# A change to a kernel

A Trainium2 kernel in raw Bass. Each change is traced through the code before it is run; then its result is given, and at the end why.

## The inputs

From the reference program:

~~~python
D_MODEL = 1024
BATCH = 1
SEQ = 256
DEPTH = 2
GRID_W = 64
CTX_LEN = 256
N_MIXERS = 4
Q_BLOCK = 128
ROPE_THETA = 10000.0
NORM_EPS = 1e-6
CONV_WIDTH = 31
CONV_PAD = CONV_WIDTH // 2
GQA_HEADS = 16
GQA_KV_HEADS = 4
GQA_GROUP = GQA_HEADS // GQA_KV_HEADS
GQA_HEAD_DIM = D_MODEL // GQA_HEADS
POOL_WINDOWS = (2, 4, 8, 16)
POOL_GROUP = D_MODEL // len(POOL_WINDOWS)
MLA_HEADS = 16
MLA_NOPE = 64
MLA_ROPE = 32
MLA_V = 64
MLA_QK = MLA_NOPE + MLA_ROPE
MLA_Q_LORA = 768
MLA_KV_LORA = 256
D_FF = 4 * D_MODEL
N_CONV = (DEPTH + 3) // N_MIXERS
N_GQA = (DEPTH + 2) // N_MIXERS
N_POOL = (DEPTH + 1) // N_MIXERS
N_MLA = DEPTH // N_MIXERS
MEM_LEN = 256
EPS = 1e-6
N_NORMS = 8
D_FF_2 = 2816
RW_HEADS = 8
RW_HEAD_DIM = 64
RW_WIDTH = RW_HEADS * RW_HEAD_DIM
RW_DECAY_RANK = 64
RW_AAA_RANK = 64
RW_GATE_RANK = 128
RW_LN_EPS = 64e-5
RW_SIZES = (RW_WIDTH, RW_WIDTH, RW_WIDTH, RW_DECAY_RANK, RW_AAA_RANK, RW_GATE_RANK)
RT_HEADS = 4
RT_KEY_DIM = 128
RT_VAL_DIM = 128
def setup_inputs(seed=0):
    out = dict(first_inputs(seed))
    for name, value in second_inputs(seed + 1).items():
        if name != "x":
            out[name + "_2"] = value
    return out
def setup_inputs(seed=0):
    import zlib
    import numpy as np
    out = dict(_drawn_inputs(seed))
    spreads = {}
    factors = {'conv_b_dw': 3.282,
     'conv_ln_b': 5.32,
     'gqa_q_norm': 8.0,
     'gqa_k_norm': 8.0,
     'rw_ln_g_2': 4.845,
     'rw_ln_b_2': 4.373,
     'rt_gn_g_2': 3.887,
     'rt_gn_b_2': 3.958,
     'dsa_q_norm_g_2': 6.167,
     'dsa_kv_norm_g_2': 8.0,
     'sc_conv_b_2': 48.675}
    for name, (base, spread) in spreads.items():
        noise = np.random.default_rng([zlib.crc32(name.encode()), seed]).standard_normal(out[name].shape)
        drawn = base * np.exp(spread * noise) if base else spread * noise
        out[name] = __import__('jax').numpy.asarray(drawn.astype(out[name].dtype))
    for name, factor in factors.items():
        out[name] = (out[name] * factor).astype(out[name].dtype)
    return out
~~~

## The kernel

This version passes the check below. Parts that the changes do not touch are left out, as marked.

~~~python
from contextlib import ExitStack, contextmanager
import numpy as np
import concourse.bass as bass
from concourse import mybir
F32 = mybir.dt.float32
F32R = mybir.dt.float32r
ACT = mybir.ActivationFunctionType
ALU = mybir.AluOpType
AX = mybir.AxisListType.X
P = 128
T = 256
D = 1024
KT = D // P
RING = 4
WHOLE = 3
HALVES = 3
# ... lines 17 to 25 left out
GROUP_PANELS = 2 * KT
# ... lines 27 to 51 left out
    at, n = {}, 0
    for name, width in table:
        at[name] = (n, width)
# ... lines 55 to 58 left out
def first_stream():
    mods, splits = "m" * GROUP_PANELS, "s" * (2 * KT)
# ... lines 61 to 66 left out
SPLIT_AT = [n for n, kind in enumerate(FIRST) if kind == "s"]
# ... lines 68 to 131 left out
    split = iter(np.concatenate([np.stack([pw1[:KT], pw1[KT:]], 1).reshape(-1, P, D), k_panels(a["conv_w_pw2"][0])]))
# ... lines 133 to 179 left out
def vector_columns(a):
    two = lambda v: np.concatenate([v[0], v[0]])
# ... lines 182 to 199 left out
        self.key, self.eng, self.plan, self.n = key, eng, plan, 0
    def step(self, ins, name=None):
        self.n += 1
        if name is not None:
            self.plan[self.key, name] = self.n
    def base(self, name):
        self.plan[self.key, name] = self.n
# ... lines 207 to 212 left out
def build(nc, const, vec, xs, mem, weights, out, plan):
    with ExitStack() as ctx:
# ... lines 215 to 222 left out
        split = sb("HS2", 28 + 2 * KT * T + 4 * T + 108, dt=F32R)
# ... lines 224 to 227 left out
        X = sb("X", KT, 2 * T)
        H = sb("H", KT, 2 * T)
        RS = sb("RS", 2, 2 * T)
        MOD = sb("MOD", 96, 2)
        GS = sb("GS", 4, KT, 2)
        small = sb("small", 64)
        ROOTS = small[:, 48:52]
        with ExitStack() as convolution:
            HID = convolution.enter_context(nc.sbuf_tensor("HID", [P, 11, 2, 2 * T], F32R))
            CH = convolution.enter_context(nc.sbuf_tensor("CH", [P, 2, KT, 2 * T], F32R))
        arena = sb("arena", 22528)
        ps = ctx.enter_context(nc.psum_tensor("ps", [P, 8, 512], F32))
        full = [sem(f"panel_full{s}") for s in range(RING)]
        natives_done = sem("natives_done")
        lowers_ready = sem("lowers_ready")
        uppers_ready = sem("uppers_ready")
        splits_used = sem("splits_used")
        x_restored = sem("x_restored")
        pe_done, act_done, dve_done, pool_done = (sem(f"{k}_done") for k in ("pe", "act", "dve", "pool"))
        sems = {"pe": pe_done, "act": act_done, "dve": dve_done, "pool": pool_done, "native": natives_done,
                "split": splits_used}
        def at(key, name):
            return plan.get((key, name), 1)
# ... lines 251 to 282 left out
        LAT = slice(T, 2 * T)
        ACC = lambda k: ps[:, 4 + k // 2, (k % 2) * T:(k % 2 + 1) * T]
# ... lines 285 to 305 left out
        QR, QS, QN = area(10240, 32), area(10272, 32), area(10304, 32)
# ... lines 307 to 309 left out
        PR = area(10240, 3, 2 * T)
        PT = area(11776, 2, 2 * T)
        SBI = area(12800, 2, T)
        AS = area(13312, 64, 4)
# ... lines 314 to 316 left out
        HG = sb("HG", 4, KT)
        ROOT8, DG = RS[:, 0, 0:8], RS[:, 1, :]
        ROOT_BANK = (2, 3)
        by_half = ps[:, 2:4, 0:T]
        half_gain = lambda half: lambda k: HG[:, half, k:k + 1]
# ... lines 322 to 327 stand in the diff
        RV, RG, RO, RP = area(5120, 2, 512), Y[:, 0:4, :], Y[:, 4:8, :], area(8192, 2, 512)
        used_up, _ = CON_AT["gqa_cos"]
        GSQ, GRR = area(9216, 2, 512), con[:, used_up:used_up + 1024].rearrange("p (q t) -> p q t", q=2)
        KA1 = small[:, 52:56]
        KK_BANK = (7, 5)
# ... lines 333 to 339 left out
        AT, BT, KTM, VT = area(8192, 2, 512), area(9216, 2, 512), area(10240, 2, 512), area(14848, 2, 512)
        PC = small[:, 16:32].rearrange("p (m c) -> p m c", m=4)
        MK, AL = area(16384, 16, 4, 64), area(20480, 2, 16, 64)
# ... lines 343 to 346 left out
        CHUNKS = (slice(0, 64), slice(64, P))
# ... lines 348 to 363 left out
        AS2 = AS.rearrange("p (n x) e -> p n x e", x=2)
        XA_UNITS = [(h, t, 2) for h in range(4) for t in range(2)]
        DSA_ORDER = [(2 * m + x, t) for m in range(4) for t in range(2) for x in range(2)]
        stored = HID[:, :, :, :].rearrange("p a b c -> p (a b c)")
        YU = HS2[:, 1, :, :]
# ... lines 369 to 374 stand in the diff
        @block.sync
        def _(sp):
            sp.dma_start(vecs[:, :], vec).then_inc(inputs_in[1], 16)
            sp.dma_start(con[:, 0:CON_HEAD], const[:, 0:CON_HEAD]).then_inc(inputs_in[0], 16)
            total = plan.get(("panel", "total"), RING)
            for n in range(total):
                if n >= RING:
                    native, split = freed(n - RING)
                    if native:
                        sp.wait_ge(natives_done, native)
# ... lines 385 to 392 left out
        def _(pe):
# ... lines 394 to 396 left out
            def panel(i=None, back=0):
                n = NATIVE_AT[natives[0]] if natives[0] < len(NATIVE_AT) else panels[0]
                panels[0] += 1
                natives[0] += 1
                slot, value = n % RING, 16 * (n // RING + 1)
                pe.wait_ge(full[slot], value if i is None else 16 * (TURN // RING) * i + value)
                return ring[:, slot, :]
            def used(ins, name=None):
                ins.then_inc(natives_done, 1)
                if name is not None:
                    plan["native", name] = natives[0]
# ... lines 408 to 410 left out
            def feature_tile(dst, rhs, w, per_k=None, first=True, name=None):
# ... lines 412 to 415 left out
                used(ins, name)
# ... lines 417 to 425 left out
            splits = [0]
            def split_panel(i=None):
                slot = splits[0] % HALVES
                panels[0] += 1
                splits[0] += 1
                pe.wait_ge(lowers_ready, splits[0] if i is None else splits[0] + i * TURN)
                return WS[:, slot, 0, :], WS[:, slot, 1, :]
            def three_products(dst, w, cut, upper, lower, first, last):
                pe.matmul(dst, w[0][:, cut], upper, start=first, stop=False, skip_group_check=True)
                pe.matmul(dst, w[0][:, cut], lower, start=False, stop=False, skip_group_check=True)
                return pe.matmul(dst, w[1][:, cut], upper, start=False, stop=last, skip_group_check=True)
# ... lines 437 to 457 left out
            def split_section(tag, size):
                plan["panel", tag], plan["split", tag] = panels[0], splits[0]
                sections.append((panels[0], size))
# ... lines 461 to 469 left out
            def hidden_loop(tag, tiles, kinds):
# ... lines 471 to 475 left out
                def up(t, i=None):
                    if i is not None or t >= 2:
                        value = d0 + steps * (t - 2) + read
# ... lines 479 to 485 left out
                def down(t, i=None):
                    value = d0 + steps * t + steps
# ... lines 488 to 667 left out
            def queries(u):
                if u >= 4:
                    pe.wait_ge(act_done, at("act", f"kq_raw{u - 4}"))
                for q in range(2):
                    split_tile(ps[:, KQ_BANK[u], q * T:(q + 1) * T], f"kq{u}", q == 0, lambda half, k: CH[:, half, k, LAT])
                    if u == KEYS and q == 0:
                        key_sum(0)
                        key_sum(1)
            def value_rows(n):
                w = split_panel()
                for k in range(4 * n, 4 * n + 4):
                    cut = slice(k % 4 * T, k % 4 * T + T)
# ... lines 680 to 685 left out
                ins.then_inc(splits_used, 1)
                plan["split", "gv"] = splits[0]
            split_section("gqa", GQA_PANELS)
            first_two((ps[:, 0, :], ps[:, 1, :]), (True, True), "gqa", conv_halves)
            plan["split", "kq0"], plan["split", "kq1"] = splits[0], splits[0]
            queries(2)
            queries(3)
            query_sums(2)
            kq_rotated(0)
            queries(4)
            query_sums(3)
            kq_rotated(1)
            queries(5)
# ... lines 699 to 704 left out
            kq_rotated(4)
            value_rows(1)
            kq_rotated(5)
            pe.wait_ge(act_done, at("act", "kq_rms1"))
            for k in range(KT):
# ... lines 710 to 726 stand in the diff
                        if w >= 2:
                            pe.wait_ge(act_done, at("act", f"{tag}_pt{w - 2}"))
                        nl = units[w][2]
                        for l in range(nl):
                            ins = pe.transpose(ps[:, 4 + w % 2, l * P:(l + 1) * P],
                                               PR[:, w % 3, l * P:(l + 1) * P], ident)
                        s.step(ins.then_inc(pe_done, 1), f"{tag}_t{w}")
                    w = u - 3
                    if w >= 0:
                        if w >= 4 and w % 2 == 0:
                            pe.wait_ge(dve_done, at("dve", f"{tag}_o{w - 3}"))
                        pe.wait_ge(act_done, at("act", f"{tag}_pt{w}"))
                        nl = units[w][2]
                        for l in range(nl):
                            ins = pe.matmul(out_of(w), value(w, l), PT[:, w % 2, l * P:(l + 1) * P],
                                            start=(l == 0), stop=(l == nl - 1), skip_group_check=True)
                        s.step(ins.then_inc(pe_done, 1), f"{tag}_pv{w}")
            def paired_attention():
                n = len(GQA_PAIRS)
                for p in range(n + 3):
                    if p < n:
# ... lines 748 to 753 left out
                        for x in range(2):
                            rows = slice(64 * x, 64 * x + 64)
# ... lines 756 to 798 left out
            def row_products(tag, tiles, src, wait, first=0, last=None):
                for r in range(first, last or tiles):
                    w = panel()
                    pe.wait_ge(*after(*wait(r)))
                    for k in range(KT):
                        ins = pe.matmul(ACC(k), w[:, k * P:(k + 1) * P], src(r), start=(r == 0 and k % 2 == 0),
                                        stop=(r == tiles - 1), skip_group_check=True)
                        if r == tiles - 1 and k in (1, 3, 5):
                            s.step(ins.then_inc(pe_done, 1), f"{tag}.acc{k // 2}")
                    used(ins, f"{tag}_out{r}")
# ... lines 809 to 821 left out
            def out_tiles(tag, wait):
                order = [*range(4, KT), *range(4)]
                for j in range(KT):
# ... lines 825 to 827 left out
                    if j >= WHOLE:
# ... lines 829 to 832 left out
                        ins.then_inc(splits_used, 1)
# ... lines 834 to 852 left out
            def sums_pre(tag):
                pe.wait_ge(dve_done, at("dve", f"{tag}_f2"))
                for j in range(2):
                    ins = pe.matmul(ps[:, 2, 0:T], ones, HL(j), start=(j == 0), stop=(j == 1), skip_group_check=True)
                s.step(ins.then_inc(pe_done, 1), tag + "_sum")
            def pair(bank, name, first=None):
                if first:
                    first_two((ps[:, bank, 0:T], ps[:, bank, T:2 * T]), (True, False), first, sums=True)
                    plan["split", name] = splits[0]
# ... lines 862 to 864 left out
            def split_rows(bank, n, name):
                w = split_panel()
                for k in (2 * n, 2 * n + 1):
                    cut = slice(k % 2 * 512, k % 2 * 512 + 512)
# ... lines 869 to 874 left out
                ins.then_inc(splits_used, 1)
                plan["split", name] = splits[0]
            def memory_pair(tag, i, bank, part=range(2)):
                for x in part:
                    w = panel()
# ... lines 880 to 888 left out
                    used(ins, f"{tag}_kv{i}")
# ... lines 890 to 892 left out
            def token_roots(tag):
                pe.wait_ge(dve_done, at("dve", tag + "_inv"))
                for t in range(2):
                    ins = pe.matmul(ps[:, 3, 2 * t:2 * t + 2], RS[:, 1, t * P:(t + 1) * P], ident[:, 0:2], start=(t == 0),
                                    stop=True, skip_group_check=True)
# ... lines 898 to 920 stand in the diff
                    pe.wait_ge(*after(*ready(q)))
                    s.step(pe.matmul(ps[:, bank + q, :], what, buf[:, 2 * q:2 * q + 2, :], start=True, stop=True).then_inc(pe_done, 1), f"{tag}_mean{q}")
            def group_squares(tag, what, sq):
                for q in range(2):
                    pe.wait_ge(act_done, at("act", f"{tag}_sq{q}"))
                    s.step(pe.matmul(ps[:, 2 + q, :], what, sq[:, q, :], start=True, stop=True).then_inc(pe_done, 1), f"{tag}_var{q}")
            ffn("f0")
            split_section("m0", M0_PANELS)
# ... lines 929 to 1110 left out
            def s_products(ch):
                t, lo = ch // 2, 64 * (ch % 2)
                for m in range(4):
                    for first in (True, False):
                        for x in range(2):
                            h, kl = 2 * m + x, 64 * x
                            cut = slice(h * 64, (h + 1) * 64)
                            keys = (BT if first else KTM)[lo:lo + 64, t, cut]
# ... lines 1119 to 1267 left out
        def _(act):
# ... lines 1269 to 1282 left out
            def mod_norm(tag, layer, which, segs, wait, last, shift=True, square=True, before=None):
# ... lines 1284 to 1289 left out
                for k in range(KT if shift else 0):
                    for g in segs:
                        act.wait_ge(dve_done, at("dve", f"{tag}g{k}_{g}"))
                        m = layer * 48 + 24 * which + k
                        ins = act.activation(H[:, k, g * T:(g + 1) * T], H[:, k, g * T:(g + 1) * T], ACT.Identity,
                                             bias=MOD[:, m, g:g + 1])
                        s.step(ins.then_inc(act_done, 1), f"{tag}h{k}" if g == segs[-1] else None)
            def upper(tag, n, i=None):
                split = at("split", tag) + n
                panel = SPLIT_AT[split] if split < len(SPLIT_AT) else at("panel", tag) + n
                value = 16 * (panel // RING + 1)
                act.wait_ge(full[panel % RING], value if i is None else value + i * 16 * (TURN // RING))
                if i is not None or split >= HALVES:
                    used = split - HALVES + 1
                    act.wait_ge(splits_used, used if i is None else used + i * TURN)
                act.copy(WS[:, split % HALVES, 0, :], ring[:, panel % RING, :]).then_inc(uppers_ready, 1)
# ... lines 1306 to 1321 left out
            def hidden_act(tag, tiles, kinds, func, nxt=None):
# ... lines 1323 to 1327 left out
                def step_(t, i=None):
                    if kinds == 1:
                        used = q0 + after_up(t, kinds) + 1
# ... lines 1331 to 1374 left out
            for k in range(KT):
                act.wait_ge(dve_done, at("dve", f"n0_x{k}"))
                for g in range(2):
                    part = slice(g * T, (g + 1) * T)
                    s.step(act.activation(CH[:, 0, k, part], H[:, k, part], ACT.Identity, bias=MOD[:, k, g:g + 1],
                                          scale=GS[:, 0, k, g:g + 1]).then_inc(act_done, 1), f"pw1_u{k}")
# ... lines 1381 to 1436 left out
            for k in range(KT):
                for g in range(2):
                    part = slice(g * T, (g + 1) * T)
                    act.wait_ge(dve_done, at("dve", f"n1g{k}_{g}"))
                    s.step(act.activation(CH[:, 0, k, part], H[:, k, part], ACT.Identity, bias=mlp_shift(0, g)(k)).then_inc(act_done, 1),
# ... lines 1442 to 1445 left out
            for p, (kind, t) in enumerate(MLP0):
                if kind == "up":
                    act.wait_ge(splits_used, at("split", "mlp0") + max(p + 1, 2))
# ... lines 1449 to 1460 left out
            for k in range(KT):
                for g in range(2):
                    part = slice(g * T, (g + 1) * T)
                    act.wait_ge(dve_done, at("dve", f"n2g{k}_{g}"))
                    s.step(act.activation(CH[:, 0, k, part], H[:, k, part], ACT.Identity, bias=MOD[:, 48 + k, g:g + 1]).then_inc(act_done, 1),
                           f"gqa_u{k}")
            def kq_rms(u):
                act.wait_ge(pe_done, at("pe", f"kq_sum{u}"))
                s.step(act.activation(KQR[:, u % 2, :], ps[:, 2 + u % 2, :], ACT.Sqrt, bias=eps6, scale=1.0 / 64).then_inc(act_done, 1),
# ... lines 1470 to 1475 left out
            for u in range(UNITS):
                if u >= KEYS:
                    upper("gqa", 2 * u + 1)
                act.wait_ge(splits_used, at("split", f"kq{u}"))
# ... lines 1480 to 1483 left out
                s.step(act.activation(KQ[:, u, :], got, ACT.Identity, scale=v("gqa_q") if u >= KEYS else 1.0).then_inc(act_done, 1), f"kq_raw{u}")
# ... lines 1485 to 1488 left out
                if KEYS <= u < UNITS - 1:
                    upper("gqa", 2 * u + 2)
# ... lines 1491 to 1496 left out
            s.step(act.activation(QR, ps[:, 2, 0:32], ACT.Sqrt, bias=eps6, scale=1.0 / 64).then_inc(act_done, 1), "q_rms")
            act.wait_ge(splits_used, at("split", "gv"))
            for q in range(2):
                s.step(act.copy(GV[:, 2 * q:2 * q + 2, :], ps[:, 4 + q, :].rearrange("p (t c) -> p t c", t=2)).then_inc(act_done, 1), "gv")
            act.wait_ge(pe_done, at("pe", "memsum"))
            s.step(act.activation(RS[:, 0, 0:T], ps[:, 3, 0:T], ACT.Sqrt, bias=eps6, scale=1.0 / D).then_inc(act_done, 1), "memrms")
            def attention(tag, units, scale):
                for u in range(len(units) + 1):
                    if u < len(units):
                        L = units[u][2] * P
# ... lines 1507 to 1513 stand in the diff
                pt(tag, units, len(units) - 1)
            def pt(tag, units, w):
                L = units[w][2] * P
                act.wait_ge(pe_done, at("pe", f"{tag}_t{w}"))
                if w >= 2:
                    act.wait_ge(pe_done, at("pe", f"{tag}_pv{w - 2}"))
                s.step(act.copy(PT[:, w % 2, 0:L], ps[:, 4 + w % 2, 0:L]).then_inc(act_done, 1), f"{tag}_pt{w}")
            n_pairs = len(GQA_PAIRS)
            for p in range(n_pairs + 3):
                w = p - 2
                if 0 <= w < n_pairs:
# ... lines 1525 to 1527 left out
                    for x in range(2):
                        s.step(act.copy(PT2[:, w % 2, x, :], ps[:, 4 + x, :]).then_inc(act_done, 1), f"gqa_pt{w}")
                if p < n_pairs:
                    act.wait_ge(dve_done, at("dve", f"gqa_max{p}"))
                    for x in range(2):
                        s.step(act.activation(PR2[:, p % 3, x, :], ps[:, 2 * (p % 2) + x, :], ACT.Exp, bias=AS2[:, p, x, 0:1],
                                              scale=QS[:, 2 * p + x:2 * p + x + 1], accum_out=AS2[:, p, x, 1:2]).then_inc(act_done, 1), f"gqa_exp{p}")
            def output_upper(j):
                if j < KT - WHOLE:
                    upper("wo", j)
                elif j < KT - 1:
                    upper("mlp1", j - KT + WHOLE)
            for b in range(4):
                act.wait_ge(dve_done, at("dve", f"gqa_o{4 * b + 3}"))
                s.step(act.copy(HS2[:, 0, 2 * b:2 * b + 2, :], GO[:, 2 * b:2 * b + 2, :]).then_inc(act_done, 1), f"go_high{b}")
            squares("n3", lambda k: X[:, k, LAT], lambda k: H[:, k, LAT], KT, ("dve", "wo_{}"), output_upper)
            upper("mlp1", 2)
# ... lines 1545 to 1549 left out
            def scaled(tag, k):
                s.step(act.activation(TMP[:, k, :], ACC(k), ACT.Identity, scale=POST_GAIN[tag](k)).then_inc(act_done, 1), f"{tag}_s{k}")
            def post_norm(tag, ready, nxt=None, last=False, cast=()):
                for b in range(4):
                    for n in cast if b == 2 else ():
                        upper(tag + "_out", n)
                    act.wait_ge(*after(*ready(b)))
                    s.step(act.activation(H[:, 2 * b:2 * b + 2, LAT], ps[:, 4 + b, :].rearrange("p (k t) -> p k t", k=2),
                                          ACT.Square).then_inc(act_done, 1), f"{tag}sq{b}")
                for k in range(4 if last else 0):
                    scaled(tag, k)
                if nxt:
                    upper(nxt, 2)
                rms(tag, T, D)
                for k in range(4, KT if last else 4):
                    scaled(tag, k)
            def square_pair(tag, b):
                s.step(act.activation(H[:, 2 * b:2 * b + 2, LAT], X[:, 2 * b:2 * b + 2, LAT], ACT.Square).then_inc(act_done, 1), f"{tag}_sq{b}")
            def root(tag):
                if tag == "f0":
                    act.wait_ge(pe_done, at("pe", tag + "_sum"))
                    ins = act.activation(RS[:, 1, 0:T], ps[:, 2, 0:T], ACT.Sqrt, bias=eps6, scale=1.0 / D)
# ... lines 1572 to 1575 left out
            def pre_norm(tag, gain, wait, first=False):
                for k in range(KT):
                    act.wait_ge(*after(*wait(k)))
                    s.step(act.activation(HS2[:, 0, k, :], XL(k), ACT.Identity, scale=gain(k)).then_inc(act_done, 1), f"{tag}_u{k}")
                    if k % 2:
                        square_pair(tag, k // 2)
                if first:
                    upper(tag, 2)
# ... lines 1584 to 1589 left out
            def ffn(tag, which, wait, nxt=None):
                pre_norm(tag, gain_of(which), wait, tag == "f0")
                hidden_act(tag, FF2_TILES, 2, ACT.Silu, nxt)
                post_norm(tag, lambda b: ("pe", f"{tag}.acc{b}") if b < 3 else ("split", tag + ".last"), nxt, tag == "f3")
            def memory_out(tag, i, bank):
                if i < 2:
                    evacuate(f"{tag}_kv{i}", "native", XK[:, 2 * i:2 * i + 2, :], ps[:, bank, :].rearrange("p (x t) -> p x t", x=2))
                else:
                    half = slice((2 * i - 4) * P, (2 * i - 2) * P)
                    evacuate(f"{tag}_kv{i}", "native", XV[:, :, half].rearrange("p t (x c) -> p t x c", x=2),
                             ps[:, bank, :].rearrange("p (x t c) -> p t x c", x=2, t=2))
            def xattn(tag, which, wait, nxt):
                for k in range(KT):
                    act.wait_ge(*after(*wait(k)))
                    s.step(act.activation(XG[:, k, :], XL(k), ACT.Identity, scale=gain_of(which - 1)(k)).then_inc(act_done, 1), f"{tag}_g{k}")
                for b in range(4):
                    square_pair(tag, b)
                memory_out(tag, 3, 3)
# ... lines 1608 to 1616 stand in the diff
                    s.step(act.activation(sq[:, q, :], buf[:, 2 * q:2 * q + 2, :], ACT.Square).then_inc(act_done, 1), f"{tag}_sq{q}")
            def group_roots(tag, rr, n, eps):
                for q in range(2):
                    act.wait_ge(pe_done, at("pe", f"{tag}_var{q}"))
                    s.step(act.activation(rr[:, q, :], ps[:, 2 + q, :], ACT.Sqrt, bias=eps, scale=1.0 / n).then_inc(act_done, 1), f"{tag}_rms{q}")
# ... lines 1622 to 1628 left out
            act.wait_ge(splits_used, at("split", "rt_v"))
            for t in range(2):
                s.step(act.activation(RV[:, t, :], ps[:, 4 + t, :], ACT.Identity, scale=ROOTS[:, 2 * t:2 * t + 1]).then_inc(act_done, 1), "rt_v")
# ... lines 1632 to 1647 left out
            for m in range(4):
                s.step(act.activation(AA[:, m * T:(m + 1) * T], ps[:, 2 + m // 2, (m % 2) * T:(m % 2 + 1) * T],
                                      ACT.Sigmoid, bias=v("a0", m)).then_inc(act_done, 1))
            for m in range(4):
                s.step(act.activation(LW[:, m * T:(m + 1) * T], ps[:, m // 2, (m % 2) * T:(m % 2 + 1) * T], ACT.Sigmoid,
                                      bias=v("w0", m)).then_inc(act_done, 1), "rw_sig")
            act.wait_ge(act_done, s.n)
            for m in range(4):
                s.step(act.activation(KP[:, m * T:(m + 1) * T], AA[:, m * T:(m + 1) * T], ACT.Identity, scale=v("k_a", m),
                                      bias=KA1[:, m:m + 1]).then_inc(act_done, 1), "rw_kp")
            s.step(act.activation(EN, LW, ACT.Copy, scale=-float(np.exp(-0.5))).then_inc(act_done, 1), "rw_decay")
            act.activation(small[:, 1:2], eps6, ACT.Sqrt)
            act.wait_ge(natives_done, at("native", "rw_low"))
            for q in range(2):
                s.step(act.copy(RWG[:, 2 * q:2 * q + 2, :], ps[:, 4 + q, :].rearrange("p (m t) -> p m t", m=2)).then_inc(act_done, 1), "rw_g")
# ... lines 1663 to 1670 left out
            s.step(act.activation(EP, LC, ACT.Exp).then_inc(act_done, 1), "rw_ep")
            act.wait_ge(dve_done, at("dve", "rw_excl"))
            s.step(act.activation(EN, LC, ACT.Exp, scale=-1.0).then_inc(act_done, 1), "rw_en")
            s.step(act.activation(EX, EX, ACT.Exp).then_inc(act_done, 1), "rw_ex")
            act.wait_ge(dve_done, at("dve", "rw_rkp"))
            for m in range(4):
                s.step(act.activation(LW[:, m * T:(m + 1) * T], LW[:, m * T:(m + 1) * T], ACT.Identity,
                                      scale=v("r_k", m)).then_inc(act_done, 1), "rw_rk")
# ... lines 1679 to 1731 left out
            s.step(act.activation(WI, ps[:, 3, T:T + 16].rearrange("p (t h) -> p t h", t=2), ACT.Copy,
                                  scale=512 ** -0.5).then_inc(act_done, 1), "ds_w")
# ... lines 1734 to 1774 left out
        def _(dve):
# ... lines 1776 to 1809 left out
            def lower(tag, n, i=None):
                split = at("split", tag) + n
                panel = SPLIT_AT[split] if split < len(SPLIT_AT) else at("panel", tag) + n
                dve.wait_ge(uppers_ready, split + 1 if i is None else split + 1 + i * TURN)
                dve.tensor_tensor(WS[:, split % HALVES, 1, :], ring[:, panel % RING, :],
                                  WS[:, split % HALVES, 0, :].bitcast(F32), ALU.subtract).then_inc(lowers_ready, 1)
# ... lines 1816 to 1833 left out
            two = lambda ap: ap.rearrange("p (m t) -> p m t", m=2)
            wide = lambda ap: ap.unsqueeze(1).to_broadcast([P, 2, T])
            both = lambda r: wide(RS[:, r, 0:T])
# ... lines 1837 to 1846 left out
            def hidden_dve(tag, tiles, kinds, nxt=None, held_x=None):
# ... lines 1848 to 1852 left out
                def step_(t, i=None):
# ... lines 1854 to 1860 left out
                    if kinds == 2:
# ... lines 1862 to 1868 left out
                        if i is not None or t >= 2:
                            used = q0 + per * (t - 1) + kinds
# ... lines 1871 to 1873 left out
                    if kinds == 1 and (i is not None or t >= 2):
                        used = q0 + per * (t - 1) + kinds
# ... lines 1876 to 1911 left out
            def mod_add(g):
                dve.wait_ge(pe_done, at("pe", f"mod_turned{g}"))
                turned = ps[:, 7, 32 * g:32 * g + 32].rearrange("p (m c x) -> p c m x", m=4, c=4)
                bias = v("b_mod", 16 * g, 16).rearrange("p (c m) -> p c m", c=4).unsqueeze(3).to_broadcast([P, 4, 4, 2])
# ... lines 1916 to 1929 left out
            for k in range(KT):
                for g in range(2):
                    part = slice(g * T, (g + 1) * T)
# ... lines 1933 to 2021 left out
            for k in range(KT):
                dve.wait_ge(act_done, at("act", f"mlp0_u{k}"))
                for g in range(2):
                    part = slice(g * T, (g + 1) * T)
                    s.step(dve.scalar_tensor_tensor(out=CH[:, 1, k, part], in0=H[:, k, part], scalar=mod(0, 3, k, g),
                                                    in1=CH[:, 0, k, part].bitcast(F32), op0=ALU.add,
                                                    op1=ALU.subtract).then_inc(dve_done, 1), f"mlp0_l{k}")
            for p, (kind, t) in enumerate(MLP0):
                got = ps[:, TILE_BANK[p % 4], :]
                if kind == "up":
# ... lines 2032 to 2038 left out
                    s.step(dve.tensor_tensor(HID[:, slot, 1, :], RELU2[:, t % 2, :], HID[:, slot, 0, :].bitcast(F32),
                                             ALU.subtract).then_inc(dve_done, 1), f"mlp0_h{t}")
                else:
                    dve.wait_ge(splits_used, at("split", "mlp0") + p + 1)
# ... lines 2043 to 2051 left out
            lower("gqa", 2)
            mod_norm("n2", 2, (0, 1))
            for k in range(KT):
                dve.wait_ge(act_done, at("act", f"gqa_u{k}"))
                for g in range(2):
                    part = slice(g * T, (g + 1) * T)
                    s.step(dve.scalar_tensor_tensor(out=CH[:, 1, k, part], in0=H[:, k, part], scalar=mod(1, 0, k, g),
                                                    in1=CH[:, 0, k, part].bitcast(F32), op0=ALU.add,
                                                    op1=ALU.subtract).then_inc(dve_done, 1), f"gqa_l{k}")
# ... lines 2061 to 2080 left out
            lower("gqa", 7)
            kq_rotated(0)
            lower("gqa", 8)
# ... lines 2084 to 2086 left out
            lower("gqa", 11)
            kq_rotated(3)
            kq_rotated(4)
            dve.wait_ge(act_done, at("act", "q_rms"))
            s.step(dve.reciprocal(QR, QR).then_inc(dve_done, 1))
            dve.wait_ge(dve_done, s.n)
# ... lines 2093 to 2104 stand in the diff
                    if 1 <= u <= len(units):
                        w = u - 1
                        L = units[w][2] * P
                        dve.wait_ge(act_done, at("act", f"{tag}_exp{w}"))
                        s.step(dve.reciprocal(AS[:, w % 64, 3:4], AS[:, w % 64, 1:2]).then_inc(dve_done, 1))
                        dve.wait_ge(dve_done, s.n)
                        s.step(dve.tensor_scalar(PR[:, w % 3, 0:L], PR[:, w % 3, 0:L], AS[:, w % 64, 3:4], None,
                                                 ALU.mult).then_inc(dve_done, 1), f"{tag}_p{w}")
                    w = u - 3
                    if w >= 0 and w % 2:
                        dve.wait_ge(pe_done, at("pe", f"{tag}_pv{w}"))
                        s.step(dve.tensor_copy(out_dst(w), out_src(w)).then_inc(dve_done, 1), f"{tag}_o{w}")
# ... lines 2117 to 2124 left out
            for p in range(n_pairs + 4):
                mem_norm(p)
                if p < n_pairs:
                    dve.wait_ge(pe_done, at("pe", f"gqa_s{p}"))
                    for x in range(2):
                        s.step(dve.reduce_max(AS2[:, p, x, 2:3], ps[:, 2 * (p % 2) + x, :], AX).then_inc(dve_done, 1))
# ... lines 2131 to 2145 left out
            for b in range(4):
                dve.wait_ge(act_done, at("act", f"go_high{b}"))
                two_heads = slice(2 * b, 2 * b + 2)
                s.step(dve.tensor_tensor(HS2[:, 1, two_heads, :], GO[:, two_heads, :], HS2[:, 0, two_heads, :].bitcast(F32),
                                         ALU.subtract).then_inc(dve_done, 1), "go_low")
# ... lines 2151 to 2155 left out
            for j in range(KT):
                if j < WHOLE:
                    output_lower(j)
                dve.wait_ge(*after("native" if j < WHOLE else "split", f"wo_{j}"))
# ... lines 2160 to 2191 left out
            def lower_inputs(tag, gain, k0, k1, folds=(0, 5)):
                for k in range(k0, k1):
# ... lines 2194 to 2196 left out
                    s.step(dve.scalar_tensor_tensor(out=HS2[:, 1, k, :], in0=X[:, k, LAT], scalar=gain(k),
                                                    in1=HS2[:, 0, k, :].bitcast(F32), op0=ALU.mult,
                                                    op1=ALU.subtract).then_inc(dve_done, 1), f"{tag}_l{k}")
# ... lines 2200 to 2209 left out
            def post_norm(tag, nxt=None, gain=None):
                if restored[0]:
                    dve.wait_ge(x_restored, restored[0])
                fold_squares(tag, nxt if gain else None)
                def rooted(k, n=1):
                    part = X[:, k:k + n, LAT]
                    root = RS[:, 0, 0:T].unsqueeze(1).to_broadcast([P, n, T])
                    s.step(dve.tensor_tensor(part, part, root, ALU.mult).then_inc(dve_done, 1), f"{tag}_r{k + n - 1}")
                def added(k):
                    dve.wait_ge(dve_done, at("dve", f"{tag}_r{k if k < 2 else k | 1}"))
                    s.step(dve.scalar_tensor_tensor(out=X[:, k, LAT], in0=ACC(k), scalar=POST_GAIN[tag](k), in1=X[:, k, LAT],
                                                    op0=ALU.mult, op1=ALU.add).then_inc(dve_done, 1), f"{tag}_z{k}")
                rooted(0)
                added(0)
                rooted(1)
                rooted(2, 2)
                added(1)
                added(2)
                rooted(4, 2)
                added(3)
                added(4)
                rooted(6, 2)
                for k in range(5, KT):
                    added(k)
                if gain:
                    lower_inputs(nxt, gain, 0, KT)
                else:
                    for i in range(3):
                        fold(nxt, i)
                s.step(dve.scalar_tensor_tensor(out=RS[:, 1, LAT], in0=RS[:, 0, 0:T], scalar=EPS, in1=RS[:, 0, 0:T],
                                                op0=ALU.mult, op1=ALU.mult).then_inc(dve_done, 1))
                dve.wait_ge(dve_done, s.n)
            def last_post_norm(tag):
# ... lines 2243 to 2246 left out
                for b in range(4):
                    dve.wait_ge(act_done, at("act", f"{tag}_s{2 * b + 1}"))
                    s.step(dve.tensor_tensor(TP(b), TP(b), both(0), ALU.mult).then_inc(dve_done, 1), f"{tag}_t{b}")
# ... lines 2250 to 2252 left out
            def ffn(tag, nxt=None, gain=None, held_x=None):
                pre_invert(tag)
                hidden_dve(tag, FF2_TILES, 2, nxt, held_x)
                if nxt:
                    post_norm(tag, nxt, gain)
                else:
# ... lines 2259 to 2271 stand in the diff
                for q in range(2):
                    dve.wait_ge(pe_done, at("pe", f"{tag}_mean{q}"))
                    pairs = buf[:, 2 * q:2 * q + 2, :]
                    s.step(dve.scalar_tensor_tensor(out=pairs, in0=ps[:, bank + q, :].rearrange("p (m t) -> p m t", m=2),
                                                    scalar=-1.0 / n, in1=pairs, op0=ALU.mult, op1=ALU.add).then_inc(dve_done, 1), f"{tag}_cen{q}")
            def row_lowers(section, first, count):
                part = slice(first, first + count)
                dve.wait_ge(act_done, at("act", section + "_high"))
                s.step(dve.tensor_tensor(LOWERED[first], Y[:, part, :], YU[:, part, :].bitcast(F32),
                                         ALU.subtract).then_inc(dve_done, 1), section + "_low")
# ... lines 2282 to 2292 left out
            lower("f0", 2)
            ffn("f0", "m0", norm_gain(2))
            pre_invert("m0")
            for u in range(4):
                lowers("m0", 2 * u + 3, 2 * u + 5)
                dve.wait_ge(splits_used, at("split", f"rt_qk{u}"))
                s.step(dve.tensor_tensor(two(RQK[:, u, :]), two(ps[:, u % 2, :]), both(1), ALU.mult).then_inc(dve_done, 1), f"rt_raw{u}")
            inverse_root("f0", "m0")
            for n in range(4):
                lower("m0", 11 + n)
# ... lines 2303 to 2317 left out
            for u in range(2):
                lowers("m0", 15 + 2 * u, 17 + 2 * u)
                dve.wait_ge(splits_used, at("split", f"rt_g{u}"))
                s.step(dve.tensor_tensor(RG[:, 2 * u:2 * u + 2, :], two(ps[:, u % 2, :]), both(1), ALU.mult).then_inc(dve_done, 1), f"rt_graw{u}")
# ... lines 2322 to 2324 left out
            for u in range(7):
                lowers("m0", 19 + 2 * u, min(21 + 2 * u, M0_PANELS))
                dve.wait_ge(splits_used, at("split", f"rw_p{u}"))
                now = RAW[:, u % 2, :, 1:T + 1]
                s.step(dve.tensor_tensor(now, two(ps[:, u % 2, :]), both(1), ALU.mult).then_inc(dve_done, 1), f"rw_raw{u}")
                dve.wait_ge(dve_done, s.n)
                s.step(dve.tensor_tensor(P2[:, 2 * u:2 * u + 2, :], RAW[:, u % 2, :, 0:T], now, ALU.subtract).then_inc(dve_done, 1))
# ... lines 2332 to 2385 left out
            def retention(n):
                if n < 4:
                    part = GRR.rearrange("p q (n t) -> p q n t", n=4)[:, :, n, :]
# ... lines 2389 to 2409 left out
            for t in range(2):
                for m in range(2):
                    dve.wait_ge(pe_done, at("pe", f"rw_mm{t}_{m}"))
                    units = MK[:, 8 * t + 4 * m:8 * t + 4 * m + 4, :, :].rearrange("p (i x) e t -> p x i e t", x=2)
# ... lines 2414 to 2418 left out
            for t in range(2):
                units = slice(8 * t, 8 * t + 8)
# ... lines 2421 to 2533 left out
            for u, (h, t) in enumerate(DSA_ORDER):
                L = (t + 1) * P
# ... lines 2536 to 2545 left out
            for t in range(2):
                L = (t + 1) * P
# ... lines 2548 to 2557 left out
            for t in range(2):
                L = (t + 1) * P
# ... lines 2560 to 2563 left out
            for half in (1, 0):
                dve.wait_ge(act_done, at("act", f"y_high{half}"))
                part = slice(4 * half, 4 * half + 4)
# ... lines 2567 to 2615 left out
    plan = {}
    for _ in range(2):
        nc = bacc.Bacc("TRN2", target_bir_lowering=False, num_devices=1)
        ins = [nc.dram_tensor(n, arrays[n].shape, F32, kind="ExternalInput").ap() for n in arrays]
# ... lines 2620 to 2629 left out
~~~

## The check

Each version is built for the chip and then run in the instruction-level simulator with its race detector on. The run must end, and the outputs must be finite and agree with the reference within bounds. A version can fail by a data race, a semaphore race, a deadlock, NaN or inf, wrong values, a read of memory that it has not written, or a refusal by the build. The simulator fills memory that was never written with NaN and refuses most reads of bytes that still belong to an earlier tile. The race detector takes semaphore waits and drains, with what follows from them, as order. Queue order serves between TensorE's matmuls and transposes, except in the row-tile case below; on another engine it does not order a compute instruction's write after an earlier compute instruction's read, whatever the distance. It also counts as data races, when nothing orders them, two engines on one PSUM bank and 32-partition quadrant, reads included; two matmuls from different row tiles of one tiling mode into one bank and quadrant; and two Pool instructions in which different Q7 cores both read or both write the same 16 partitions, the cores being counted from each operand's start partition. A wait on an engine's compute instruction covers its earlier compute instructions. Most reads of SBUF or PSUM bytes last written under another tensor's name are refused, padding included.

## Change 1, to the kernel above

~~~diff
--- before.py
+++ after.py
@@ -322,6 +322,7 @@
         norm_gain = lambda which: lambda k: v("norm_g", which * 8 + k)
         POST_GAIN = {"f0": half_gain(0), "m0": norm_gain(3), "x0": norm_gain(5), "f1": half_gain(1), "f2": half_gain(2),
                      "m1": norm_gain(11), "x1": norm_gain(13), "f3": half_gain(3)}
+        score_bank = lambda tag, u: (0, 2, 3)[u % 3] if tag in ("x0", "x1") else u % 4
         XK, XV = MKV[:, 0:4, :], MKV[:, 4:8, :].rearrange("p (l a) t -> p l (a t)", l=2)
         XQ, XO, XG = area(2048, 4, T), area(3072, 4, T), area(4096, KT, T)
         RQK, RROT = area(2048, 4, 512), area(4096, 2, 512)
@@ -369,6 +370,7 @@
         YL = stored[:, 5184:5184 + KT * T].rearrange("p (k t) -> p k t", k=KT)
         LOWERED = {4: stored[:, 8220:8220 + 4 * T].rearrange("p (k t) -> p k t", k=4),
                    2: stored[:, 9244:9244 + 2 * T].rearrange("p (k t) -> p k t", k=2)}
+        XOL = stored[:, 4124:4124 + 4 * T].rearrange("p (k t) -> p k t", k=4)
         BIR, IDR = HTS[:, 0, :, :], HTS[:, 1, 0, 0:P]
         DSA_UNITS = [(h, t, t + 1) for h in range(8) for t in range(2)]
         block = ctx.enter_context(nc.Block())
@@ -710,17 +712,23 @@
                 pe.wait_ge(act_done, at("act", f"memsq{k}"))
                 ins = pe.matmul(ps[:, 3, 0:T], ones, MSQ[:, k, :], start=(k == 0), stop=(k == KT - 1))
             s.step(ins.then_inc(pe_done, 1), "memsum")
-            def attention(tag, units, score, value, out_of, bias=None):
+            def attention(tag, units, score, value, out_of, bias=None, late=None):
+                banks = 3 if late else 4
                 for u in range(len(units) + 3):
                     if u < len(units):
-                        if u >= 4:
-                            pe.wait_ge(act_done, at("act", f"{tag}_exp{u - 4}"))
+                        if u >= banks:
+                            pe.wait_ge(act_done, at("act", f"{tag}_exp{u - banks}"))
+                        if late and u in (0, 4):
+                            pe.wait_ge(dve_done, at("dve", f"{tag}_q{u // 4}"))
                         a, b = score(u)
                         keys = units[u][2] * P
-                        ins = pe.matmul(ps[:, u % 4, 0:keys], a, b, start=True, stop=(bias is None), skip_group_check=True)
+                        dst = ps[:, score_bank(tag, u), 0:keys]
+                        ins = pe.matmul(dst, a, b, start=True, stop=(bias is None), skip_group_check=True)
                         if bias is not None:
-                            ins = pe.matmul(ps[:, u % 4, 0:keys], *bias(u), start=False, stop=True, skip_group_check=True)
+                            ins = pe.matmul(dst, *bias(u), start=False, stop=True, skip_group_check=True)
                         s.step(ins.then_inc(pe_done, 1), f"{tag}_s{u}")
+                    if late:
+                        late(u)
                     w = u - 2
                     if 0 <= w < len(units):
                         pe.wait_ge(dve_done, at("dve", f"{tag}_p{w}"))
@@ -898,23 +906,41 @@
                 s.step(ins.then_inc(pe_done, 1), tag + "_roots")
             def xattn(tag):
                 memory_pair(tag, 3, 3)
-                for h in range(4):
-                    w = panel()
-                    for k in range(KT):
+                w = {}
+                def query(h, first, last):
+                    if first == 0:
+                        w[h] = panel()
+                    for k in range(first, last):
                         if h == 0:
                             pe.wait_ge(act_done, at("act", f"{tag}_g{k}"))
-                        ins = pe.matmul(ps[:, h // 2, (h % 2) * T:(h % 2 + 1) * T], w[:, k * P:(k + 1) * P], XG[:, k, :],
+                        ins = pe.matmul(ps[:, h // 2, (h % 2) * T:(h % 2 + 1) * T], w[h][:, k * P:(k + 1) * P], XG[:, k, :],
                                         start=(k == 0 and h % 2 == 0), stop=(k == KT - 1), skip_group_check=True)
-                    used(ins, f"{tag}_q{h}")
-                    if h == 1:
-                        sums_pre(tag)
+                    if last == KT:
+                        used(ins, f"{tag}_q{h}")
+                query(0, 0, KT)
+                sums_pre(tag)
+                query(1, 0, KT)
+                query(2, 0, 2)
                 pe.wait_ge(act_done, at("act", f"{tag}_kv3"))
-                pe.wait_ge(dve_done, at("dve", f"{tag}_q1"))
+                rest_of_queries = {0: (2, 2, 4), 1: (2, 4, KT), 2: (3, 0, 4), 3: (3, 4, KT)}
+                def late(u):
+                    if u in rest_of_queries:
+                        query(*rest_of_queries[u])
                 attention(tag, XA_UNITS,
                           lambda u: (XQ[:, u // 2, (u % 2) * P:(u % 2 + 1) * P], XK[:, u // 2, :]),
                           lambda u, l: XV[:, l, (u // 2) * P:(u // 2 + 1) * P],
-                          lambda u: ps[:, 6 + u // 2 % 2, (u % 2) * P:(u % 2 + 1) * P])
-                row_products(tag, 4, lambda r: XO[:, r, :], lambda r: ("dve", f"{tag}_o7"))
+                          lambda u: ps[:, 6 + u // 2 % 2, (u % 2) * P:(u % 2 + 1) * P], late=late)
+                row_products(tag, 4, lambda r: XO[:, r, :], lambda r: ("dve", f"{tag}_o1"), 0, 1)
+                split_section(tag + "_out", 3)
+                for r in range(1, 4):
+                    pe.wait_ge(dve_done, at("dve", f"{tag}_low{max(r, 2)}"))
+                    w = split_panel()
+                    for k in range(KT):
+                        ins = three_products(ACC(k), w, slice(k * P, (k + 1) * P), YU[:, r, :], XOL[:, r, :], False, r == 3)
+                        if r == 3 and k in (1, 3, 5):
+                            s.step(ins.then_inc(pe_done, 1), f"{tag}.acc{k // 2}")
+                    ins.then_inc(splits_used, 1)
+                    plan["split", f"{tag}_out{r}"] = splits[0]
                 sums_post(tag)
             def group_means(tag, buf, what, bank, ready):
                 for q in range(2):
@@ -1507,7 +1533,7 @@
                         act.wait_ge(dve_done, at("dve", f"{tag}_max{u}"))
                         if u >= 3:
                             act.wait_ge(pe_done, at("pe", f"{tag}_t{u - 3}"))
-                        s.step(act.activation(PR[:, u % 3, 0:L], ps[:, u % 4, 0:L], ACT.Exp, bias=AS[:, u % 64, 0:1], scale=scale,
+                        s.step(act.activation(PR[:, u % 3, 0:L], ps[:, score_bank(tag, u), 0:L], ACT.Exp, bias=AS[:, u % 64, 0:1], scale=scale,
                                               accum_out=AS[:, u % 64, 1:2]).then_inc(act_done, 1), f"{tag}_exp{u}")
                     if u >= 2:
                         pt(tag, units, u - 2)
@@ -1608,9 +1634,14 @@
                 root(tag)
                 act.activation(small[:, 1:2], eps6, ACT.Exp)
                 attention(tag, XA_UNITS, P ** -0.5)
+                upper(tag + "_out", 0)
+                for part in (slice(1, 3), slice(3, 4)):
+                    act.wait_ge(dve_done, at("dve", f"{tag}_o{2 * part.stop - 1}"))
+                    s.step(act.copy(YU[:, part, :], XO[:, part, :]).then_inc(act_done, 1), f"{tag}_high{part.stop - 1}")
+                    upper(tag + "_out", part.stop - 2)
                 act.activation(small[:, 1:2], eps6, ACT.Sqrt)
                 uppers(nxt, 0, 2)
-                post_norm(tag, lambda b: ("pe", f"{tag}.acc{b}") if b < 3 else ("native", f"{tag}_out3"), nxt)
+                post_norm(tag, lambda b: ("pe", f"{tag}.acc{b}") if b < 3 else ("split", f"{tag}_out3"), nxt)
             def group_squares(tag, buf, sq):
                 for q in range(2):
                     act.wait_ge(dve_done, at("dve", f"{tag}_cen{q}"))
@@ -2093,12 +2124,14 @@
             s.step(dve.tensor_scalar(QS, QR, 64 ** -0.5, None, ALU.mult).then_inc(dve_done, 1))
             s.step(dve.tensor_scalar(QN, QR, -64 ** -0.5, None, ALU.mult).then_inc(dve_done, 1), "q_scale")
             kq_rotated(5)
-            def attention(tag, units, scale, out_src, out_dst):
+            def attention(tag, units, scale, out_src, out_dst, queries=None):
                 for u in range(len(units) + 3):
+                    if queries and u in (0, 4):
+                        queries(u // 4)
                     if u < len(units):
                         L = units[u][2] * P
                         dve.wait_ge(pe_done, at("pe", f"{tag}_s{u}"))
-                        s.step(dve.reduce_max(AS[:, u % 64, 2:3], ps[:, u % 4, 0:L], AX).then_inc(dve_done, 1))
+                        s.step(dve.reduce_max(AS[:, u % 64, 2:3], ps[:, score_bank(tag, u), 0:L], AX).then_inc(dve_done, 1))
                         dve.wait_ge(dve_done, s.n)
                         s.step(dve.tensor_scalar(AS[:, u % 64, 0:1], AS[:, u % 64, 2:3], -scale, None, ALU.mult).then_inc(dve_done, 1),
                                f"{tag}_max{u}")
@@ -2259,13 +2292,19 @@
                     last_post_norm(tag)
             def xattn(tag, which, nxt, gain, held_x):
                 pre_invert(tag)
+                def queries(q):
+                    dve.wait_ge(natives_done, at("native", f"{tag}_q{2 * q + 1}"))
+                    s.step(dve.tensor_tensor(XQ[:, 2 * q:2 * q + 2, :], two(ps[:, q, :]), both(1), ALU.mult).then_inc(dve_done, 1), f"{tag}_q{q}")
+                attention(tag, XA_UNITS, P ** -0.5, lambda w: ps[:, 6 + w // 2 % 2, 0:T], lambda w: XO[:, w // 2, :], queries)
+                lower(tag + "_out", 0)
+                for part in (slice(1, 3), slice(3, 4)):
+                    dve.wait_ge(act_done, at("act", f"{tag}_high{part.stop - 1}"))
+                    s.step(dve.tensor_tensor(XOL[:, part, :], XO[:, part, :], YU[:, part, :].bitcast(F32),
+                                             ALU.subtract).then_inc(dve_done, 1), f"{tag}_low{part.stop - 1}")
+                    lower(tag + "_out", part.stop - 2)
                 inverse_root(held_x, tag)
                 for b in range(4):
                     restore(held_x, b)
-                for q in range(2):
-                    dve.wait_ge(natives_done, at("native", f"{tag}_q{2 * q + 1}"))
-                    s.step(dve.tensor_tensor(XQ[:, 2 * q:2 * q + 2, :], two(ps[:, q, :]), both(1), ALU.mult).then_inc(dve_done, 1), f"{tag}_q{q}")
-                attention(tag, XA_UNITS, P ** -0.5, lambda w: ps[:, 6 + w // 2 % 2, 0:T], lambda w: XO[:, w // 2, :])
                 lowers(nxt, 0, 2)
                 post_norm(tag, nxt, gain)
             def centered(tag, buf, n, bank):
~~~

### Trace

1. The hunks, in order.
 - `score_bank`: for x0/x1 scores use PSUM banks (0, 2, 3)[u % 3], otherwise u % 4.
 - `XOL`: a view of `stored` (tensor HID), elements 4124 to 5148.
 - PE `attention`: `late`, three-bank recycling, waits on `{tag}_q0` and `{tag}_q1` at u = 0 and 4, scores into `score_bank`.
 - PE `xattn`: queries are cut up and spread into the attention loop (bank 0 for h = 0, 1; bank 1 for h = 2, 3). `row_products` runs only r = 0, with its wait moved from `o7` to `o1`. Rows 1 to 3 become split products from YU and XOL into ACC (banks 4 to 7).
 - ACT `attention`: Exp reads `score_bank`.
 - ACT `xattn`: upper copies of XO into YU, three `upper` calls, and `post_norm` now waits on `split`.
 - DVE `attention`: `queries` at u = 0 and 4, reduce_max on `score_bank`.
 - DVE `xattn`: attention moves before `inverse_root` and `restore`; XOL and the three `lower` calls are added.

2. `score_bank`. x0 and x1 have 8 units of two key tiles, so 256 columns each. The sequence for u = 0..7 is 0, 2, 3, 0, 2, 3, 0, 2. Bank 1 is left out, which leaves it for queries h = 2, 3. For other tags the function returns u % 4 as before.
 Could ACT or DVE use another bank than PE? All three index by the same function and tag, so no.

3. XOL. 4 * 256 = 1024 elements from 4124 end at 5148, below YL's 5184, and HID holds 11 * 2 * 512 = 11264 per partition. Only rows 1..3 are written (`XOL[:, part, :]` for slices 1:3 and 3:4), and the PE loop reads r = 1, 2, 3, so no unwritten row is read. Writer and readers use the same tensor. The lines around HID's previous use are partly left out.

4. PE score banks at the first trips.
 - u = 0, bank 0: this bank held queries 0 and 1. PE waits on `{tag}_q0`, whose DVE instruction reads `ps[:, 0, :]`, so the reader has finished.
 - u = 1, bank 2: this bank held the `sums_pre` result. `q0` multiplies by `both(1)`, the root in RS, after `pre_invert(tag)`. The lines of `root` for this tag are left out, but the root must exist before that multiply.
 - u = 2, bank 3: this bank held memory pair 3, and PE waits on act `{tag}_kv3` before attention.
 - u = 3, bank 0 again: PE waits on `exp0`. ACT issues exp0 after waiting for `max0`, so DVE's read of bank 0 is covered too.
 - u = 7, bank 2: PE waits on `exp4`, the last user of bank 2. The recycling closes.

5. Query counts. `query(2, 0, 2)` opens a panel before attention; `late(0)` and `late(1)` finish it and call `used`. `late(2)` opens panel 3 and `late(3)` uses it. Never are two panels open with an unreported `used`, so `plan["native", name] = natives[0]` still names the right count. `start` is true at h = 2, k = 0 only, clearing bank 1 once; h = 3 begins with its bits clear in its own columns and overwrites.

6. Does the interleaving deadlock? DVE at u = 4 waits for native `q3`, issued in PE's `late(3)`. Before it, PE at u = 3 needs only `exp0`. After it, PE needs `p1` for t1 and `pt0` for pv0. DVE issues p1 at its u = 2 and ACT issues pt0 at its u = 2. PE at u = 4 then waits for `q1`, which DVE makes at once. `q1` reads bank 1, which no score uses. No cycle appears.

7. The attention outputs. `out_of` is `ps[:, 6 + u // 2 % 2, ...]`: units 0, 1 go to bank 6, units 2, 3 to bank 7, units 4, 5 to bank 6, units 6, 7 to bank 7. DVE empties a pair at odd w: `dve.wait_ge(pe_done, at("pe", f"{tag}_pv{w}"))`, then `tensor_copy` named `{tag}_o{w}`. So o5 reads bank 6 and o7 reads bank 7.
 PE's loop waits on `o{w - 3}` for w >= 4 and even: w = 4 waits on o1, w = 6 waits on o3. Neither o5 nor o7 is waited for inside the loop.

8. `row_products(tag, 4, ..., lambda r: ("dve", f"{tag}_o1"), 0, 1)` follows the loop. For r = 0 it waits for the panel and for dve o1, already met at w = 4. It then writes ACC(k) for k = 0..7, where ACC is `ps[:, 4 + k // 2, ...]`: k = 4, 5 write bank 6 and k = 6, 7 write bank 7, all 128 partitions, with start at even k. The source XO[:, 0, :] is indeed complete at o1. The destination is the question: can these matmuls meet the o5 and o7 copies?

9. Test for an indirect order.
 - PE's last waits are p7 before t7 and act pt7 before pv7. DVE issues p7 at its u = 8, and o5 comes after it in that same trip, so p7 does not cover o5. o7 comes at DVE's u = 10, after it has waited for pv7.
 - pt7 on ACT waits for t7 and pv5, neither of which depends on o5 or o7.
 - The panel wait depends on the ring's DMA, released by a panel four back, here the query panel h = 0; that has no tie to o7.
 - The full body of `row_products` is printed and has no other wait.
 The previous version waited on o7, which covered both copies. Nothing now orders the PE writes of banks 6 and 7 after DVE's reads of them.

10. Effect. DVE can start o7 only once pv7 completes, while PE goes on to the matmuls behind pv7. The Trainium skill's PSUM page says TensorE writing while VectorE reads the same bank and quadrant is a collision that the hardware does not arbitrate, and that colliding reads return wrong data. Here the same bytes are overwritten too: o7 reads columns 0:256 of bank 7, exactly ACC(6).

11. Remaining places.
 - Rows 1..3 wait on `low2` or `low3`, which follow ACT's `high` copies, which wait on o5 and o7; these later products are ordered, but only after r = 0 has already written.
 - `three_products` continues with first False, so it adds onto r = 0.
 - ACT copies into YU and DVE subtracts into XOL after `high{...}`; these operands are SBUF.
 - ACT's post_norm waits on split `{tag}_out3`, which is incremented by PE. The ordering of `uppers` and `lowers` is three added to each engine in the same order.
 - `XOL` and `YU` for the later sections have printed waits only in part.

12. Weighing. Queries, score banks and splits close on the printed lines. The r = 0 row product does not: PE writes banks 6 and 7 with no wait behind it that covers DVE's o5 and o7 copies. The o7 pair lacks order on every schedule, first in x0, so the detector should report it before any output comparison. The forecast is a data race in PSUM.

Verdict before the run: it fails with a data race (chance of passing: 4 in 100).

### Result

The version failed with a data race.

~~~text
PsumBankConflict: PSUM bank conflict (core 0): PE WRITE(ps) and the earlier DVE READ(ps) both use PSUM bank 6, partitions 0-31, and nothing orders them: the earlier instruction is DVE instruction #1470 and engine PE is only synchronized with DVE instructions through #1469.
Prior Instruction I-18795 : DVE TensorCopy wait:S[pe_done]>=247 out=[dt.float32@arena_set+3584:[[22528, 128], [1, 256]]] in=[dt.float32@ps_set+3072:[[4096, 128], [1, 256]]]  update:S[dve_done]++1
Current Instruction I-9676 :  PE Matmult out=[dt.float32@ps_set+3072:[[4096, 128], [1, 256]]] in=[dt.float32@arena_set+3072:[[22528, 128], [1, 256]], dt.float32@ring_set+1536:[[4096, 128], [1, 128]]] start_tensor_calc=True stop_tensor_calc=False tile_size=(128, 128) tile_position=(0, 0) 
~~~

## Trying a fix

Steps 8 and 9 found it. DVE #1470 copies bank 6 to arena 3584, XO[:, 2], so it is o5; #1469 is p7. PE multiplies XO[:, 0] at arena 3072 by ring column 512, hence ACC(4). The o1 wait must become o7, covering both banks.

~~~diff
--- before.py
+++ after.py
@@ -931,5 +931,5 @@
                           lambda u, l: XV[:, l, (u // 2) * P:(u // 2 + 1) * P],
                           lambda u: ps[:, 6 + u // 2 % 2, (u % 2) * P:(u % 2 + 1) * P], late=late)
-                row_products(tag, 4, lambda r: XO[:, r, :], lambda r: ("dve", f"{tag}_o1"), 0, 1)
+                row_products(tag, 4, lambda r: XO[:, r, :], lambda r: ("dve", f"{tag}_o7"), 0, 1)
                 split_section(tag + "_out", 3)
                 for r in range(1, 4):
~~~

The wait for o7 covers o5 too, so banks 6 and 7 are read before row 0 writes them, in x0 and x1. DVE reaches o7 after pv7, which PE issues first, so no cycle arises. Counts and space stay as they were. Rows 1 to 3 follow low2, issued after o7. The remaining risk is a hidden fault in HID's reuse by XOL or in the delayed restore, whose lines are partly left out. Chance of passing: 84 in 100.

The patched version passed the check.

The run confirms that ordering row 0 after o7 removes the race and that the other hunks pass with it; the patched version was not run on a chip. The patch cures the fault but adds more order than needed: `ACC(0)` to `ACC(3)` lie in banks 4 and 5, already free after pt6 and pt7, and now wait too. So the wait before the whole row did not have to become o7, as the try said: a wait for o5 before `ACC(4)` and one for o7 before `ACC(6)` would order the same pairs. Given up is row 0's early start, so this wait is as before the change. The check reports no other place.

## Why change 1 failed

The deciding rule is the check's, and it agrees with the Trainium skill's PSUM page: two engines on one bank and quadrant need an order, whatever the source operand needs. Before the change the wait on `("dve", f"{tag}_o7")` supplied it, because a wait on DVE's instruction covers the earlier ones. The hardware does not arbitrate collisions, and this write can also overwrite unread results, so on a chip the results could be wrong, depending on timing.

The trace in hindsight. Step 9 decided it, tracing that p7 precedes o5 and that no other wait reaches o5 or o7. One false expectation stands in step 12: "The o7 pair lacks order on every schedule, first in x0, so the detector should report it". The pair was indeed without order, but the message names o5 in bank 6, whose write comes earlier in PE order. That the report falls in x0 is likely but not shown: the message does not print the tag. Steps 3 and 4 leaned on partly left-out lines; the patched version keeps that code and passes, which leaves those doubts without a failure in the simulator.

To carry over. When a split loop lets its first row start on an earlier completion, check that wait, together with what the engine has already waited for, against every other engine's reads and writes of the destination banks as well as the writer of the row's source; here o1 covered XO row 0 but not o5 and o7, the last copies out of banks 6 and 7.
